# A change to a kernel

A Trainium2 kernel in Tile. Each change is traced through the code before it is run; then its result is given, and at the end why.

## The inputs

From the reference program:

~~~python
D_MODEL = 1024
BATCH = 1
SEQ = 512
DEPTH = 2
N_HEADS_ATTN = 8
HEAD_DIM = 64
ATTN_WIDTH = N_HEADS_ATTN * HEAD_DIM
ROPE_DIM = HEAD_DIM // 4
ROPE_THETA = 500000.0
IDX_HEADS = 8
IDX_DIM = 64
IDX_ROPE_DIM = IDX_DIM // 4
INDEX_TOPK = 256
Q_BLOCK = 64
LRU_WIDTH = 512
LRU_BLOCKS = 8
LRU_BLOCK_DIM = LRU_WIDTH // LRU_BLOCKS
CONV_WIDTH = 4
LRU_C = 8.0
GMLP_WIDTH = 512
GMLP_GROUPS = 8
GMLP_GROUP_DIM = GMLP_WIDTH // GMLP_GROUPS
CHUNK = 128
N_BRANCH = 3
BRANCH_WIDTH = 512
FFN_DIM = 4 * D_MODEL
PLE_DIM = 256
EPS = 1e-6
IN_SPLITS = (ATTN_WIDTH, ATTN_WIDTH, ATTN_WIDTH, IDX_HEADS * IDX_DIM, IDX_DIM, IDX_HEADS,
             LRU_WIDTH, LRU_WIDTH, GMLP_WIDTH, GMLP_WIDTH, N_BRANCH * D_MODEL)
IN_WIDTH = sum(IN_SPLITS)
kernel_name = 'hybrid_dsa_rglru_gmlp_block'
_drawn_inputs = setup_inputs
def setup_inputs(seed: int = 0) -> dict:
    key = jax.random.key(seed)
    ks = jax.random.split(key, 32)
    f32 = jnp.float32
    def nrm(k, shape, fan_in):
        return jax.random.normal(k, shape, f32) * (fan_in ** -0.5)
    def gain(k, n):
        return 1.0 + 0.05 * jax.random.normal(k, (DEPTH, n), f32)
    u = jax.random.uniform(ks[10], (DEPTH, LRU_WIDTH), f32, 0.9, 0.999)
    base = u ** (1.0 / LRU_C)
    lru_lambda = jnp.log(base) - jnp.log1p(-base)
    return {
        'x': jax.random.normal(ks[0], (BATCH, SEQ, D_MODEL), f32),
        'p': jax.random.normal(ks[1], (DEPTH, BATCH, SEQ, PLE_DIM), f32),
        'positions': jnp.broadcast_to(jnp.arange(SEQ, dtype=jnp.int32), (BATCH, SEQ)),
        'g_pre_mix': gain(ks[2], D_MODEL),
        'w_in': nrm(ks[3], (DEPTH, D_MODEL, IN_WIDTH), D_MODEL),
        'conv_w': nrm(ks[4], (DEPTH, CONV_WIDTH, LRU_WIDTH), CONV_WIDTH),
        'conv_b': 0.01 * jax.random.normal(ks[5], (DEPTH, LRU_WIDTH), f32),
        'w_rg_a': nrm(ks[6], (DEPTH, LRU_BLOCKS, LRU_BLOCK_DIM, LRU_BLOCK_DIM), LRU_BLOCK_DIM),
        'b_rg_a': 0.01 * jax.random.normal(ks[7], (DEPTH, LRU_WIDTH), f32),
        'w_rg_x': nrm(ks[8], (DEPTH, LRU_BLOCKS, LRU_BLOCK_DIM, LRU_BLOCK_DIM), LRU_BLOCK_DIM),
        'b_rg_x': 0.01 * jax.random.normal(ks[9], (DEPTH, LRU_WIDTH), f32),
        'lru_lambda': lru_lambda,
        'g_gmlp_v': gain(ks[11], GMLP_WIDTH),
        'w_spatial': nrm(ks[12], (DEPTH, GMLP_GROUPS, CHUNK, CHUNK), CHUNK),
        'b_spatial': 1.0 + 0.1 * jax.random.normal(ks[13], (DEPTH, GMLP_GROUPS, CHUNK), f32),
        'w_branch': nrm(ks[14], (DEPTH, N_BRANCH, BRANCH_WIDTH, D_MODEL), BRANCH_WIDTH),
        'w_out': nrm(ks[15], (DEPTH, D_MODEL, D_MODEL), D_MODEL),
        'g_post_mix': gain(ks[16], D_MODEL),
        'g_pre_ffn': gain(ks[17], D_MODEL),
        'w_ffn_up': nrm(ks[18], (DEPTH, D_MODEL, FFN_DIM), D_MODEL),
        'w_ffn_down': nrm(ks[19], (DEPTH, FFN_DIM, D_MODEL), FFN_DIM),
        'g_post_ffn': gain(ks[20], D_MODEL),
        'w_ple': nrm(ks[21], (DEPTH, PLE_DIM, D_MODEL), PLE_DIM),
        'w_ple_gate': nrm(ks[22], (DEPTH, D_MODEL, D_MODEL), D_MODEL),
        'g_post_ple': gain(ks[23], D_MODEL),
    }
def setup_inputs(seed=0):
    import zlib
    import numpy as np
    out = dict(_drawn_inputs(seed))
    spreads = {}
    factors = {'b_rg_a': 64.0, 'b_rg_x': 47.956, 'g_gmlp_v': 2.892, 'conv_b': 2.887}
    for name, (base, spread) in spreads.items():
        noise = np.random.default_rng([zlib.crc32(name.encode()), seed]).standard_normal(out[name].shape)
        drawn = base * np.exp(spread * noise) if base else spread * noise
        out[name] = __import__('jax').numpy.asarray(drawn.astype(out[name].dtype))
    for name, factor in factors.items():
        out[name] = (out[name] * factor).astype(out[name].dtype)
    return out
~~~

## The kernel

This version passes the check below. Parts that the changes do not touch are left out, as marked.

~~~python
from contextlib import contextmanager
import concourse.bass as bass
import concourse.tile as tile
from concourse import mybir
from concourse._compat import with_exitstack
from concourse.masks import make_identity
F32 = mybir.dt.float32
F32R = mybir.dt.float32r
BF16 = mybir.dt.bfloat16
I32 = mybir.dt.int32
AF = mybir.ActivationFunctionType
ALU = mybir.AluOpType
PSUM = bass.MemoryType.PSUM
DEPTH = 2
S = 512
D = 1024
KT = 8
TOPK = 128
EPS = 1e-6
NEG = -1.0e30
IDX_SCALE = (64 ** -0.5) * (8 ** -0.5)
ATT_SCALE = 64 ** -0.5
TILES = (
# ... lines 24 to 34 left out
TILE_AT = {n: i for i, n in enumerate(TILES)}
V_PRE, V_POST, V_FFN, V_PFFN, V_PPLE = 0, 8, 16, 24, 32
V_CW, V_CB, V_BA, V_BX, V_LAM, V_GV = 40, 56, 60, 64, 68, 72
NVEC = 76
def f32v(ap):
    return ap.bitcast(F32)
@with_exitstack
def hybrid_block_kernel(ctx, tc, xT, pT, pos, vec, bsp, freq, w_in, w_lru, w_sp, w_br, w_out, w_up, w_dn, w_ple, w_gate, out, depth=DEPTH, dbg=None):
    nc = tc.nc
    V, A, G, PE = nc.vector, nc.scalar, nc.gpsimd, nc.tensor
    cp = ctx.enter_context(tc.tile_pool(name="cp", bufs=1))
    wp = ctx.enter_context(tc.tile_pool(name="wp", bufs=1))
    tp = ctx.enter_context(tc.tile_pool(name="tp", bufs=1))
    pp = ctx.enter_context(tc.tile_pool(name="pp", bufs=1, space=PSUM))
    uid = [0]
    def nm(p):
        uid[0] += 1
        return f"{p}_{uid[0]}"
    def tmp(dt=F32):
        return tp.tile([128, S], dt, tag="tmp", name=nm("tmp"), bufs=NTMP)
    def small(n, tag="sm", bufs=8):
        return cp.tile([128, n], F32, tag=tag, name=nm(tag), bufs=bufs)
    def ps_mm():
        return pp.tile([128, 512], F32, tag="mm", name=nm("mm"), bufs=NMM)
    def ps_at():
        return pp.tile([128, 512], F32, tag="at", name=nm("at"), bufs=8 - NMM)
    def slot(tag, dt=F32, big=False):
        return cp.tile([128, 4, S] if big else [128, S], dt, tag=tag, name=nm(tag))
    NTMP = 11
    NMM = 4
    NWB = 4
    X = [cp.tile([128, S], F32, tag=f"X{k}", name=f"X{k}") for k in range(KT)]
    ident = cp.tile([128, 128], F32, tag="ident", name="ident")
    make_identity(nc, ident)
    ones2 = cp.tile([128, 2], F32, tag="ones2", name="ones2")
    V.memset(ones2, 1.0)
    mhalf = cp.tile([128, 4], F32, tag="mhalf", name="mhalf")
    V.memset(mhalf, -0.5)
    BIAS = [cp.tile([128, 128 * (t + 1)], BF16, tag=f"bias{t}", name=f"bias{t}") for t in range(4)]
    tri = BIAS[0]
    G.memset(tri, 0.0)
    G.affine_select(out=tri, in_=tri, compare_op=ALU.is_ge, fill=NEG, base=0, pattern=[[-1, 128]], channel_multiplier=1)
    fq = cp.tile([128, 8], F32, tag="fq", name="fq")
    posi = cp.tile([128, 4], I32, tag="posi", name="posi")
    ropeC = cp.tile([128, S], F32, tag="ropeC", name="ropeC")
    ropeS = cp.tile([128, S], F32, tag="ropeS", name="ropeS")
    def rope_tables():
        pf = small(4)
        V.tensor_copy(pf, posi)
        ang = small(32, "ang", 5)
        a3 = ang.rearrange("p (t f) -> p t f", t=4)
        V.tensor_tensor(a3, pf[:, :, None].to_broadcast([128, 4, 8]), fq[:, None, :].to_broadcast([128, 4, 8]), op=ALU.mult)
        two_pi = 6.283185307179586
        c1 = 6.28125
        c2 = 0.0019340515136718750
        c3 = two_pi - c1 - c2
        magic = 12582912.0
        for dst, quarter in ((ropeC, 0.25), (ropeS, 0.0)):
            n = small(32, "ang", 5)
            V.tensor_scalar(n, ang, 1.0 / two_pi, quarter, op0=ALU.mult, op1=ALU.add)
            V.tensor_scalar(n, n, magic, magic, op0=ALU.add, op1=ALU.subtract)
            r = small(32, "ang", 5)
            V.scalar_tensor_tensor(r, n, -c1, ang, op0=ALU.mult, op1=ALU.add)
            V.scalar_tensor_tensor(r, n, -c2, r, op0=ALU.mult, op1=ALU.add)
            V.scalar_tensor_tensor(r, n, -c3, r, op0=ALU.mult, op1=ALU.add)
            V.tensor_scalar(r, r, two_pi * quarter, 3.1415925, op0=ALU.add, op1=ALU.min)
            V.tensor_scalar(r, r, -3.1415925, None, op0=ALU.max)
            A.activation(r, r, AF.Sin)
            r3 = r.rearrange("p (t f) -> p t f", t=4)
            tok = tmp()
            t4 = tok.rearrange("p (t h c) -> p t h c", t=4, h=2)
            V.memset(tok, 1.0 if quarter else 0.0)
            for h in range(2):
                V.tensor_scalar(t4[:, :, h, 0:8], r3, 1.0 if quarter else -1.0, None, op0=ALU.mult)
                V.tensor_copy(t4[:, :, h, 8:16], r3)
            ps = ps_at()
            for t in range(4):
                PE.transpose(ps[:, t * 128:(t + 1) * 128], tok[:, t * 128:(t + 1) * 128], ident)
            A.copy(dst, ps)
    order = []
    for l in range(depth):
        def t_in(n, l=l):
            order.append((("in", l, n), w_in[l, TILE_AT[n]]))
# ... lines 118 to 141 left out
        for d in range(8):
            order.append((("out", l, d), w_out[l, d]))
        def up(hq):
            for i in range(8):
                order.append((("up", l, hq, i), w_up[l, hq * 8 + i]))
        def down(hq):
            for d in range(8):
                order.append((("dn", l, hq, d), w_dn[l, hq, d]))
# ... lines 150 to 162 left out
    LA = NWB - 1
    nprep = [0]
    nget = [0]
    def prep():
        i = nprep[0]
        nprep[0] += 1
        key, src = order[i]
        raw = wp.tile([128, 1024], F32, tag="wr", name=nm("wr"), bufs=3)
        nc.sync.dma_start(raw, src)
        if key[0] == "sp":
            r3 = raw.rearrange("p (g t) -> p g t", g=8)
            G.affine_select(out=r3, in_=r3, compare_op=ALU.is_ge, fill=0.0, base=0, pattern=[[0, 8], [1, 128]], channel_multiplier=-1)
        hi = wp.tile([128, 1024], F32R, tag="wh", name=nm("wh"), bufs=NWB)
        lo = wp.tile([128, 1024], F32R, tag="wl", name=nm("wl"), bufs=NWB)
        A.copy(hi, raw)
        V.tensor_sub(lo, raw, f32v(hi))
        prepared[key] = (hi, lo)
    def getw(key, ahead=LA):
        assert order[nget[0]][0] == key, (order[nget[0]][0], key)
        nget[0] += 1
        while nprep[0] < min(nget[0] + ahead, len(order)):
            prep()
        return prepared.pop(key)
    clk = [0.0]
    later = []
    queues = []
    def defer(us, fn):
        later.append((clk[0] + us, uid[0], fn))
        uid[0] += 1
    def run_later(force=False):
        while later:
            later.sort(key=lambda e: e[:2])
            if not force and later[0][0] > clk[0]:
                return
            later.pop(0)[2]()
    def add_task(q, gen):
        q["wait"].append(gen)
    def run_tasks():
        for q in queues:
            while len(q["act"]) < q["max"] and q["wait"]:
                q["act"].append([clk[0], q["wait"].pop(0)])
            for a in list(q["act"]):
                if a[0] <= clk[0]:
                    try:
                        a[0] = clk[0] + next(a[1])
                    except StopIteration:
                        q["act"].remove(a)
    def tick(us):
        clk[0] += us
        run_later()
        run_tasks()
    def finish(q):
        run_later(force=True)
        while q["act"] or q["wait"]:
            tick(0.3)
    def mm3(ps, wh, wl, xh, xl, start, stop):
        PE.matmul(ps, wh, xh, start=start, stop=False)
        PE.matmul(ps, wl, xh, start=False, stop=False)
        PE.matmul(ps, wh, xl, start=False, stop=stop)
    def gemm(ps, w, xs, kk, c0=0, st=None):
        h3, l3 = [v.rearrange("p (k c) -> p k c", k=kk) for v in w]
        for k in range(kk):
            if st is not None and k == kk - 2:
                st.partial()
            mm3(ps, h3[:, k, c0:c0 + 128], l3[:, k, c0:c0 + 128], xs[k][0], xs[k][1], k == 0, k == kk - 1)
            tick(0.65)
    @contextmanager
    def ordered():
        cur = nc.cur_bb
        n0 = len(cur.bb.instructions)
        yield
        last = {}
        for i in cur.bb.instructions[n0:]:
            if i.engine in last:
                tc.add_manual_dep(i, last[i.engine], mybir.DependencyInfo(mybir.DependencyClass.NoSync, mybir.DependencyReason.DATA), reason="ordered")
            last[i.engine] = i.name
    def gemm2(keys, xs, gen, st=None, at=2):
        ws = [[v.rearrange("p (k c) -> p k c", k=KT) for v in getw(key, 0)] for key in keys]
        pss = [ps_mm() for _ in keys]
        with ordered():
            for k in range(KT):
                next(gen)
                if k == at:
                    prep()
                if st is not None and k == KT - 1:
                    st.partial()
                for i in range(3):
                    for ps, (h3, l3) in zip(pss, ws):
                        PE.matmul(ps, (h3, l3, h3)[i][:, k], xs[k][i // 2], start=k == 0 and i == 0, stop=k == KT - 1 and i == 2)
        while nprep[0] < nget[0] + LA:
            prep()
        return pss
    def split(src, hi, lo, scale=None):
        if scale is None:
            A.copy(hi, src)
            V.tensor_sub(lo, src, f32v(hi))
        else:
            A.activation(hi, src, AF.Copy, scale=scale)
            V.scalar_tensor_tensor(lo, src, scale, f32v(hi), op0=ALU.mult, op1=ALU.subtract)
    class Stats:
        def __init__(self):
            self.acc = cp.tile([128, S], F32, tag="sacc", name=nm("sacc"), bufs=1)
            self.n = 0
            self.q = None
            self.ps = None
        def square(self, src):
            self.q = self.acc if self.n == 0 else tmp()
            A.activation(self.q, src, AF.Square)
        def accumulate(self):
            if 0 < self.n < KT - 1:
                G.tensor_add(self.acc, self.acc, self.q)
            self.n += 1
        def add(self, src):
            self.square(src)
            self.accumulate()
        def products(self, a, first):
            for t in range(4):
                PE.matmul(self.ps[:, 2 * t:2 * t + 2], a[:, t * 128:(t + 1) * 128], ones2, start=first and t == 0, stop=not first and t == 3)
        def partial(self):
            self.ps = ps_at()
            self.products(self.acc, True)
        def rstd_tok(self, div, tag="sm"):
            self.products(self.q, False)
            p3 = self.ps[:, 0:8].rearrange("p (t c) -> p t c", c=2)
            ms = small(4)
            V.tensor_scalar(ms, p3[:, :, 0], 1.0 / div, EPS, op0=ALU.mult, op1=ALU.add)
            r = small(4, tag, 8 if tag == "sm" else 2)
            G.tensor_tensor(r, ms, mhalf, op=ALU.pow)
            return r
        def rstd_bc(self, rt):
            ps = ps_at()
            for t in range(4):
                PE.transpose(ps[:, t * 128:(t + 1) * 128], rt[:, t:t + 1].to_broadcast([128, 128]), ident)
            return ps
    def xs_alloc():
        return [(slot(f"xh{k}", F32R), slot(f"xl{k}", F32R)) for k in range(KT)]
    def norm_row(st, div):
        rt = st.rstd_tok(div, "rt")
        r = cp.tile([128, S], F32, tag="R", name=nm("R"))
        A.copy(r, st.rstd_bc(rt))
        return rt, r
    def x_tiles(xs, g=None, st=None, post=None):
        if post is not None:
            ys, bc, gp, on_g = post
        def scaled(d):
            if post is not None and d < KT:
                V.scalar_tensor_tensor(ys[d], ys[d], gp[:, d:d + 1], bc, op0=ALU.mult, op1=ALU.mult)
        scaled(0)
        for d in range(KT):
            if post is not None:
                (G if d in on_g else V).tensor_add(X[d], X[d], ys[d])
            if st is not None and d > 0:
                st.accumulate()
            if xs is not None:
                hi, lo = xs[d]
                if g is None:
                    A.copy(hi, X[d])
                else:
                    A.activation(hi, X[d], AF.Copy, scale=g[:, d:d + 1])
                if st is not None:
                    st.square(X[d])
            scaled(d + 1)
            if xs is not None:
                if g is None:
                    V.tensor_sub(lo, X[d], f32v(hi))
                else:
                    V.scalar_tensor_tensor(lo, X[d], g[:, d:d + 1], f32v(hi), op0=ALU.mult, op1=ALU.subtract)
            yield d
        if st is not None:
            st.accumulate()
    vecs = [cp.tile([128, NVEC], F32, tag=f"vec{l}", name=f"vec{l}") for l in range(depth)]
# ... lines 334 to 342 left out
    post = None
    for l in range(depth):
        vc = vecs[l]
        def col(c):
            return vc[:, c:c + 1]
        XS = xs_alloc()
        st = Stats()
        if l == 0:
            rope_tables()
        first = gemm2([("in", l, "ki"), ("in", l, "qi0"), ("in", l, "qi1")], XS, x_tiles(XS, vc[:, V_PRE:V_PRE + 8], st, post), st=st, at=2 if l else 6)
        rt, R = norm_row(st, D)
        Cr, Sr = tmp(), tmp()
        V.tensor_mul(Cr, ropeC, R)
        G.tensor_mul(Sr, ropeS, R)
        def proj(name):
            ps = ps_mm()
            gemm(ps, getw(("in", l, name)), XS, KT)
            return ps
        SHUF = list(range(8, 16)) + list(range(0, 8)) + list(range(16, 32))
        def rope(ps, n=128):
            t1, u = tmp(), tmp()
            V.tensor_mul(t1[:n], ps[:n], Cr[:n])
            V.stream_shuffle(u[:n], ps[:n], mask=SHUF)
            G.tensor_mul(u[:n], u[:n], Sr[:n])
            G.tensor_add(t1[:n], t1[:n], u[:n])
            return t1
        def to_tokens(ps, fn):
            zz = tmp()
            A.copy(zz, ps)
            def turn():
                pt = ps_at()
                for t in range(4):
                    PE.transpose(pt[:, t * 128:(t + 1) * 128], zz[:, t * 128:(t + 1) * 128], ident)
                fn(pt.rearrange("p (t c) -> p t c", t=4))
            defer(3.5, turn)
# ... lines 378 to 380 left out
        ps = first[0]
# ... lines 382 to 388 left out
        WI = small(32, "wi", 2).rearrange("p (t h) -> p t h", t=4)
        def wi_turn():
            pw = ps_at()
            for t in range(1, 4):
                PE.transpose(pw[:, t * 128:(t + 1) * 128], wf[:, t * 128:(t + 1) * 128], ident)
            for t in range(1, 4):
                V.tensor_scalar(WI[:, t, :], pw[:, t * 128 + 64:t * 128 + 72], rt[:, t:t + 1], IDX_SCALE, op0=ALU.mult, op1=ALU.mult)
        defer(4.5, wi_turn)
        QI = []
        for j in range(4):
            ps = first[1 + j] if j < 2 else proj(f"qi{j}")
# ... lines 400 to 403 left out
        def qk_pair(qh, ql, kh, kl, qs, n):
            pr = [ps_at(), ps_at()]
            for i, (a, b) in enumerate(((qh, kh), (qh, kl), (ql, kh))):
                for s in range(2):
                    r = slice(64 * s, 64 * s + 64)
                    PE.matmul(pr[s][:, :n], a[r, qs], b[r, :n], start=i == 0, stop=i == 2)
            clk[0] += 6 * 0.216 * n / 512
            return pr
# ... lines 412 to 426 left out
        def indexer():
            sc = {t: tmp() for t in (1, 2, 3)}
            for t in (1, 2, 3):
                yield from scores(t, sc[t])
            for t in (1, 2, 3):
                yield from select(t, sc[t])
# ... lines 433 to 455 left out
        run_later(force=True)
        add_task(idxq, indexer())
        XC = []
# ... lines 459 to 477 left out
        def zv_rms():
            ss = small(4)
            for t in range(4):
                q = tmp()
                A.activation(q, gz[:, t, :], AF.Square, accum_out=ss[:, t:t + 1])
            V.tensor_scalar(ss, ss, 1.0 / 512, EPS, op0=ALU.mult, op1=ALU.add)
            rv = small(4)
            G.tensor_tensor(rv, ss, mhalf, op=ALU.pow)
            for t in range(4):
                split(gz[:, t, :], zvh[:, t, :], zvl[:, t, :], scale=rv[:, t:t + 1])
        def zv_gelu(j):
            def fn(p3):
                for t in range(4):
                    A.activation(gz[:, t, j * 128:(j + 1) * 128], p3[:, t], AF.Gelu_apprx_tanh, scale=rt[:, t:t + 1])
                if j == 3:
                    zv_rms()
            return fn
# ... lines 495 to 502 left out
        run_later(force=True)
        wsh, wsl = [w.rearrange("p (j c) -> p j c", j=4) for w in getw(("sp", l))]
        MX = []
        for j in range(4):
# ... lines 507 to 509 left out
            for hf in range(2):
                ps = ps_mm()
# ... lines 512 to 523 left out
        YC = []
# ... lines 525 to 532 left out
        A.activation(e, ay, AF.Exp, scale=-0.125)
        for _ in range(3):
            V.tensor_mul(e, e, e)
        z = small(4)
        V.tensor_scalar(z, e, 2.0, None, op0=ALU.add)
# ... lines 538 to 547 left out
        V.tensor_scalar(h, h, 2.0, None, op0=ALU.mult)
        V.tensor_scalar(y, y, 0.0, None, op0=ALU.max)
        V.tensor_add(h, h, y)
        sp8 = small(4, "sp8", 2)
        V.tensor_scalar(sp8, h, 8.0, None, op0=ALU.mult)
        nsp8 = small(4, "nsp8", 2)
        V.tensor_scalar(nsp8, h, -8.0, None, op0=ALU.mult)
        GG = []
# ... lines 556 to 564 left out
        for j in range(4):
            xc, xh, xl = XC[j]
            pr, pi = ps_mm(), ps_at()
# ... lines 568 to 575 left out
        YB = []
        AS = []
# ... lines 578 to 602 left out
        MA = [None] * 8
        def gate(n, d):
            ps = proj(f"g{n}_{d}")
            zz = tmp() if n else slot(f"B{d}")
            V.tensor_mul(zz, ps, R)
            A.activation(zz, zz, AF.Tanh, scale=0.5)
            return zz
        def branch(n, d, w, y, th):
            ps = ps_mm()
            gemm(ps, w, y, 4, c0=(d % 2) * 128)
            if n == 2:
                MA[d] = slot(f"M{d}")
                V.scalar_tensor_tensor(MA[d], th, 1.0, ps, op0=ALU.add, op1=ALU.mult)
            else:
                V.scalar_tensor_tensor(th, th, 1.0, ps, op0=ALU.add, op1=ALU.mult)
                (G if n else V).tensor_add(MA[d], MA[d], th)
        def gated(n, ys):
            for d in range(8):
                th = gate(n, d)
                if d % 2 == 0:
                    w = getw(("br", l, n, d // 2), ahead=1)
                branch(n, d, w, ys, th)
        gated(2, YC)
        finish(recq)
        KH, KL = slot("K0", F32R, True), slot("K1", F32R, True)
        VH, VL = slot("V0", F32R, True), slot("V1", F32R, True)
        Q, YA = [], [None] * 4
        def attention(j):
# ... lines 631 to 633 left out
            L = {}
            def logits(t):
                n = 128 * (t + 1)
                pr = qk_pair(qh, ql, kh, kl, slice(t * 128, (t + 1) * 128), max(n, 256))
                for s in range(2):
                    if t == 0:
                        L[-1, s] = tmp()
                    L[t, s] = L[-1, s][:, 256 * t:256 * t + n] if t < 2 else tmp()[:, :n]
                    lt = L[t, s]
                    mx = small(2, "mx", 8)
                    V.tensor_tensor_reduce(lt, pr[s][:, :n], BIAS[t], scale=-ATT_SCALE, scalar=3.0e38, op0=ALU.add, op1=ALU.min, accum_out=mx[:, 0:1])
                    A.activation(lt, lt, AF.Exp, scale=-1.0, bias=mx[:, 0:1], accum_out=mx[:, 1:2])
                    V.reciprocal(mx[:, 1:2], mx[:, 1:2])
                    A.activation(lt, lt, AF.Copy, scale=mx[:, 1:2])
            def turn(s, qp, kp):
                t0, t1, k0, k1 = 2 * qp, 2 * qp + 1, 2 * kp, 2 * kp + 1
                blocks = [(k0, t0), (k0, t1), (k1, t0), (k1, t1)]
                if k1 > t0:
                    blocks.pop(2)
                width = 128 * len(blocks)
                pt = ps_at()
                for c, (kt, t) in enumerate(blocks):
                    PE.transpose(pt[:, c * 128:(c + 1) * 128], L[t, s][:, kt * 128:(kt + 1) * 128], ident)
                clk[0] += 0.11 * len(blocks)
                ph, pl = tmp(F32R), tmp(F32R)
                split(pt[:, :width], ph[:, :width], pl[:, :width])
                return s, qp, kp, width, ph, pl
            def values(po, s, qp, kp, width, ph, pl):
                o = po[:, s * 256:(s + 1) * 256]
                k0, k1 = 2 * kp, 2 * kp + 1
                mm3p = ((k0, slice(0, 256), slice(0, 256)), (k1, slice(512 - width, 256), slice(256, width)))
                for kt, oc, pc in mm3p:
                    mm3(o[:, oc], VH[:, kt, vs], VL[:, kt, vs], ph[:, pc], pl[:, pc], kt == 0, kt == 2 * qp + 1)
                clk[0] += 0.65
            def store(po, qp):
                yh, yl = YA[j]
                for s in range(2):
                    r = slice(64 * s, 64 * s + 64)
                    qs = slice(qp * 256, (qp + 1) * 256)
                    split(po[r, s * 256:(s + 1) * 256], yh[r, qs], yl[r, qs])
# ... lines 674 to 677 left out
            po = ps_at()
# ... lines 679 to 699 left out
            po = ps_at()
# ... lines 701 to 708 left out
        def v_split(j):
            def fn(p3):
                fs = slice(j * 128, (j + 1) * 128)
                for t in range(4):
                    split(p3[:, t], VH[:, t, fs], VL[:, t, fs], scale=rt[:, t:t + 1])
                add_task(attq, attention(j))
            return fn
# ... lines 716 to 725 left out
        TH = [gate(0, d) for d in range(8)]
# ... lines 727 to 729 left out
        M = []
# ... lines 731 to 737 left out
        Y = []
        st = Stats()
        for d in range(8):
            ps = ps_mm()
            gemm(ps, getw(("out", l, d)), M, KT, st=st if d == 7 else None)
            yd = slot(f"M{d}")
            st.add(ps)
            A.copy(yd, ps)
            Y.append(yd)
        XS = xs_alloc()
        st2 = Stats()
        bc = st.rstd_bc(st.rstd_tok(D))
        post = (Y, bc, vc[:, V_POST:V_POST + 8], (1, 3, 5))
        first = gemm2([("up", l, 0, i) for i in range(3)], XS, x_tiles(XS, vc[:, V_FFN:V_FFN + 8], st2, post), st=st2)
        _, R = norm_row(st2, D)
        H = {}
        F = []
        def ffn_up(hq):
            if hq % 2 == 0:
                b = [slot(n, F32R, True) for n in ("K0", "K1", "V0", "V1")]
                H[hq] = [(b[i // 4][:, i % 4], b[2 + i // 4][:, i % 4]) for i in range(8)]
            else:
                H[hq] = [(slot(f"A{i}", F32R), slot(f"B{i}", F32R)) for i in range(8)]
            for i in range(8):
                if hq == 0 and i < 3:
                    ps = first[i]
                else:
                    ps = ps_mm()
                    gemm(ps, getw(("up", l, hq, i)), XS, KT)
                t = tmp()
                V.tensor_mul(t, ps, R)
                V.scalar_tensor_tensor(t, t, 0.0, t, op0=ALU.max, op1=ALU.mult)
                split(t, H[hq][i][0], H[hq][i][1])
        def ffn_down(hq):
            for d in range(8):
                ps = ps_mm()
                gemm(ps, getw(("dn", l, hq, d)), H[hq], KT, st=st3 if (hq, d) == (3, 7) else None)
                if hq == 0:
                    F.append(slot(f"M{d}"))
                    A.copy(F[d], ps)
                else:
                    V.tensor_add(F[d], F[d], ps)
                if hq == 3:
                    st3.add(F[d])
# ... lines 782 to 788 left out
        st3 = Stats()
# ... lines 790 to 794 left out
        r3 = st3.rstd_tok(D)
        PL = [slot("K0", F32, True), slot("K1", F32, True)]
        for c in range(2):
            w = getw(("ple", l, c), ahead=1)
            if c == 1:
                bc = st3.rstd_bc(r3)
            for i in range(4):
                ps = ps_mm()
                gemm(ps, w, [(pv[:, k], pv[:, 2 + k]) for k in range(2)], 2, c0=i * 128)
                A.copy(PL[c][:, i], ps)
        XS = xs_alloc()
        post = (F, bc, vc[:, V_PFFN:V_PFFN + 8], (1, 2, 3, 5, 6))
        first = gemm2([("gate", l, i) for i in range(3)], XS, x_tiles(XS, post=post))
        P = []
        st4 = Stats()
        for d in range(8):
            if d < 3:
                ps = first[d]
            else:
                ps = ps_mm()
                gemm(ps, getw(("gate", l, d)), XS, KT, st=st4 if d == 7 else None)
            pd = slot(f"B{d}")
            A.activation(pd, ps, AF.Tanh, scale=0.5)
            V.scalar_tensor_tensor(pd, pd, 1.0, PL[d // 4][:, d % 4], op0=ALU.add, op1=ALU.mult)
            st4.add(pd)
            P.append(pd)
        gp = small(8, "gp", 2)
        V.tensor_scalar(gp, vc[:, V_PPLE:V_PPLE + 8], 0.5, None, op0=ALU.mult)
        bc = st4.rstd_bc(st4.rstd_tok(4 * D))
        post = (P, bc, gp, (1, 3, 5) if l < depth - 1 else (0, 2, 4, 6))
    with ordered():
        for d in x_tiles(None, post=post):
            (nc.sync if d % 2 == 0 else nc.scalar).dma_start(out[d], X[d])
_FREQ = [1.0, 0.1939227432012558, 0.03760603070259094, 0.007292664609849453, 0.0014142135623842478, 0.00027424818836152554, 5.3182957344688475e-05, 1.0313385246263351e-05]
def _freq():
    import numpy as np
    return np.tile(np.array(_FREQ, np.float32), (128, 1))
def _pack(inputs):
    import numpy as np
    def c(a):
        return np.ascontiguousarray(a)
    n = {k: np.asarray(v) for k, v in inputs.items()}
    L = DEPTH
# ... lines 838 to 841 left out
    def cols(a):
        return a.reshape(L, -1, 128).transpose(0, 2, 1)
# ... lines 844 to 847 left out
    r["freq"] = _freq()
    def tiles(w, nk):
        m = w.shape[2] // 128
        return c(w.reshape(L, nk, 128, m, 128).transpose(0, 3, 2, 1, 4).reshape(L, m, 128, nk * 128))
    w = n["w_in"]
    q, k, v, qi, ki, wi, rest = np.split(w, np.cumsum([512, 512, 512, 512, 64, 8]).tolist(), axis=2)
# ... lines 854 to 856 left out
    for i, key in enumerate(("w_rg_a", "w_rg_x")):
# ... lines 858 to 869 left out
def kernel(**inputs):
# ... lines 871 to 876 left out
    for name, a in _pack(inputs).items():
        arrays[f"in_{name}_dram"] = a
        args[name] = nc.dram_tensor(f"in_{name}_dram", a.shape, mybir.dt.from_np(a.dtype), kind="ExternalInput").ap()
    args["out"] = nc.dram_tensor("out_0_dram", (8, 128, S), F32, kind="ExternalOutput").ap()
# ... lines 881 to 886 left out
~~~

## The check

Each version is built for the chip and then run in the instruction-level simulator with its race detector on. The run must end, and the outputs must be finite and agree with the reference within bounds. A version can fail by a data race, a semaphore race, a deadlock, NaN or inf, wrong values, a read of memory that it has not written, or a refusal by the build. The simulator fills memory that was never written with NaN and refuses most reads of bytes that still belong to an earlier tile. Tile gives a tile its slot at its first write; tiles of one tag take their slots in the order in which the code first writes them, while other ready work may be reordered; a deadlock over slots is found when the kernel is built. The race detector takes semaphore waits and drains, with what follows from them, as order. Queue order serves between TensorE's matmuls and transposes, except in the row-tile case below; on another engine it does not order a compute instruction's write after an earlier compute instruction's read, whatever the distance. It also counts as data races, when nothing orders them, two engines on one PSUM bank and 32-partition quadrant, reads included; two matmuls from different row tiles of one tiling mode into one bank and quadrant; and two Pool instructions in which different Q7 cores both read or both write the same 16 partitions, the cores being counted from each operand's start partition. A wait on an engine's compute instruction covers its earlier compute instructions. Most reads of SBUF or PSUM bytes last written under another tensor's name are refused, padding included.

## Change 1, to the kernel above

~~~diff
--- before.py
+++ after.py
@@ -54,14 +54,15 @@
         return tp.tile([128, S], dt, tag="tmp", name=nm("tmp"), bufs=NTMP)
     def small(n, tag="sm", bufs=8):
         return cp.tile([128, n], F32, tag=tag, name=nm(tag), bufs=bufs)
-    def ps_mm():
-        return pp.tile([128, 512], F32, tag="mm", name=nm("mm"), bufs=NMM)
-    def ps_at():
-        return pp.tile([128, 512], F32, tag="at", name=nm("at"), bufs=8 - NMM)
+    def bank():
+        return pp.tile([128, 512], F32, tag="ps", name=nm("ps"), bufs=8)
     def slot(tag, dt=F32, big=False):
         return cp.tile([128, 4, S] if big else [128, S], dt, tag=tag, name=nm(tag))
     NTMP = 11
-    NMM = 4
+    FULL = slice(0, S)
+    HALVES = (slice(0, S // 2), slice(S // 2, S))
+    def width(r):
+        return r.stop - r.start
     NWB = 4
     X = [cp.tile([128, S], F32, tag=f"X{k}", name=f"X{k}") for k in range(KT)]
     ident = cp.tile([128, 128], F32, tag="ident", name="ident")
@@ -107,7 +108,7 @@
             for h in range(2):
                 V.tensor_scalar(t4[:, :, h, 0:8], r3, 1.0 if quarter else -1.0, None, op0=ALU.mult)
                 V.tensor_copy(t4[:, :, h, 8:16], r3)
-            ps = ps_at()
+            ps = bank()
             for t in range(4):
                 PE.transpose(ps[:, t * 128:(t + 1) * 128], tok[:, t * 128:(t + 1) * 128], ident)
             A.copy(dst, ps)
@@ -219,36 +220,50 @@
         PE.matmul(ps, wh, xh, start=start, stop=False)
         PE.matmul(ps, wl, xh, start=False, stop=False)
         PE.matmul(ps, wh, xl, start=False, stop=stop)
-    def gemm(ps, w, xs, kk, c0=0, st=None):
+    def gemm(ps, w, xs, kk, c0=0, st=None, r=FULL):
         h3, l3 = [v.rearrange("p (k c) -> p k c", k=kk) for v in w]
         for k in range(kk):
             if st is not None and k == kk - 2:
                 st.partial()
-            mm3(ps, h3[:, k, c0:c0 + 128], l3[:, k, c0:c0 + 128], xs[k][0], xs[k][1], k == 0, k == kk - 1)
-            tick(0.65)
+            mm3(ps, h3[:, k, c0:c0 + 128], l3[:, k, c0:c0 + 128], xs[k][0][:, r], xs[k][1][:, r], k == 0, k == kk - 1)
+            tick(0.65 * width(r) / S)
     @contextmanager
-    def ordered():
+    def ordered(last):
         cur = nc.cur_bb
         n0 = len(cur.bb.instructions)
         yield
-        last = {}
         for i in cur.bb.instructions[n0:]:
             if i.engine in last:
                 tc.add_manual_dep(i, last[i.engine], mybir.DependencyInfo(mybir.DependencyClass.NoSync, mybir.DependencyReason.DATA), reason="ordered")
             last[i.engine] = i.name
-    def gemm2(keys, xs, gen, st=None, at=2):
+    def gemm_halves(keys, xs, evac, done):
+        ws = [getw(key, LA if i == 0 else 0) for i, key in enumerate(keys)]
+        for r in HALVES:
+            for i, w in enumerate(ws):
+                ps = bank()[:, :S // 2]
+                gemm(ps, w, xs, KT, r=r)
+                evac(i, r, ps)
+                if r is HALVES[1] and i < 2 and nprep[0] < len(order):
+                    prep()
+            done(r)
+    def gemm_arriving(keys, xs, source, ranges, arrived=None, at=2):
         ws = [[v.rearrange("p (k c) -> p k c", k=KT) for v in getw(key, 0)] for key in keys]
-        pss = [ps_mm() for _ in keys]
-        with ordered():
+        pss = [bank() for _ in keys]
+        last = {}
+        for r in ranges:
+            gen = source(r)
             for k in range(KT):
-                next(gen)
-                if k == at:
-                    prep()
-                if st is not None and k == KT - 1:
-                    st.partial()
-                for i in range(3):
-                    for ps, (h3, l3) in zip(pss, ws):
-                        PE.matmul(ps, (h3, l3, h3)[i][:, k], xs[k][i // 2], start=k == 0 and i == 0, stop=k == KT - 1 and i == 2)
+                with ordered(last):
+                    next(gen)
+                    if r is ranges[0] and k == at:
+                        prep()
+                    for i in range(3):
+                        for ps, (h3, l3) in zip(pss, ws):
+                            PE.matmul(ps[:, r], (h3, l3, h3)[i][:, k], xs[k][i // 2][:, r], start=k == 0 and i == 0, stop=k == KT - 1 and i == 2)
+                tick(0.65 * len(keys) * width(r) / S)
+            next(gen, None)
+            if arrived is not None:
+                arrived(r)
         while nprep[0] < nget[0] + LA:
             prep()
         return pss
@@ -259,77 +274,100 @@
         else:
             A.activation(hi, src, AF.Copy, scale=scale)
             V.scalar_tensor_tensor(lo, src, scale, f32v(hi), op0=ALU.mult, op1=ALU.subtract)
+    sacc = cp.tile([128, S], F32, tag="sacc", name="sacc")
     class Stats:
         def __init__(self):
-            self.acc = cp.tile([128, S], F32, tag="sacc", name=nm("sacc"), bufs=1)
-            self.n = 0
-            self.q = None
-            self.ps = None
-        def square(self, src):
-            self.q = self.acc if self.n == 0 else tmp()
-            A.activation(self.q, src, AF.Square)
-        def accumulate(self):
-            if 0 < self.n < KT - 1:
-                G.tensor_add(self.acc, self.acc, self.q)
-            self.n += 1
-        def add(self, src):
-            self.square(src)
-            self.accumulate()
-        def products(self, a, first):
-            for t in range(4):
-                PE.matmul(self.ps[:, 2 * t:2 * t + 2], a[:, t * 128:(t + 1) * 128], ones2, start=first and t == 0, stop=not first and t == 3)
-        def partial(self):
-            self.ps = ps_at()
-            self.products(self.acc, True)
-        def rstd_tok(self, div, tag="sm"):
-            self.products(self.q, False)
-            p3 = self.ps[:, 0:8].rearrange("p (t c) -> p t c", c=2)
-            ms = small(4)
-            V.tensor_scalar(ms, p3[:, :, 0], 1.0 / div, EPS, op0=ALU.mult, op1=ALU.add)
-            r = small(4, tag, 8 if tag == "sm" else 2)
-            G.tensor_tensor(r, ms, mhalf, op=ALU.pow)
-            return r
-        def rstd_bc(self, rt):
-            ps = ps_at()
-            for t in range(4):
-                PE.transpose(ps[:, t * 128:(t + 1) * 128], rt[:, t:t + 1].to_broadcast([128, 128]), ident)
+            self.n = {}
+            self.q = {}
+            self.ps = {}
+            self.rt = small(4, "rt", 4)
+        def square(self, src, r=FULL):
+            n = self.n.setdefault((r.start, r.stop), self.n.get((0, S), 0))
+            q = sacc[:, r] if n == 0 else tmp()[:, :width(r)]
+            A.activation(q, src, AF.Square)
+            self.q[r.start, r.stop] = q
+        def accumulate(self, r=FULL):
+            n = self.n[r.start, r.stop]
+            if 0 < n < KT - 1:
+                G.tensor_add(sacc[:, r], sacc[:, r], self.q[r.start, r.stop])
+            self.n[r.start, r.stop] = n + 1
+        def add(self, src, r=FULL):
+            self.square(src, r)
+            self.accumulate(r)
+        def products(self, ps, a, r, first):
+            n = width(r) // 128
+            for t in range(n):
+                PE.matmul(ps[:, 2 * t:2 * t + 2], a[:, t * 128:(t + 1) * 128], ones2, start=first and t == 0, stop=not first and t == n - 1)
+        def partial(self, r=FULL):
+            self.ps[r.start, r.stop] = bank()
+            self.products(self.ps[r.start, r.stop], sacc[:, r], r, True)
+        def rstd_tok(self, div, r=FULL):
+            key = r.start, r.stop
+            if key not in self.ps:
+                self.partial(r)
+            ps = self.ps[key]
+            self.products(ps, self.q[key], r, False)
+            n = width(r) // 128
+            ms = small(4)[:, :n]
+            V.tensor_scalar(ms, ps[:, 0:2 * n:2], 1.0 / div, EPS, op0=ALU.mult, op1=ALU.add)
+            G.tensor_tensor(self.rt[:, r.start // 128:r.stop // 128], ms, mhalf[:, :n], op=ALU.pow)
+        def rstd_bc(self, r=FULL):
+            ps = bank()[:, :width(r)]
+            for t in range(width(r) // 128):
+                c = r.start // 128 + t
+                PE.transpose(ps[:, t * 128:(t + 1) * 128], self.rt[:, c:c + 1].to_broadcast([128, 128]), ident)
             return ps
-    def xs_alloc():
-        return [(slot(f"xh{k}", F32R), slot(f"xl{k}", F32R)) for k in range(KT)]
-    def norm_row(st, div):
-        rt = st.rstd_tok(div, "rt")
-        r = cp.tile([128, S], F32, tag="R", name=nm("R"))
-        A.copy(r, st.rstd_bc(rt))
-        return rt, r
-    def x_tiles(xs, g=None, st=None, post=None):
-        if post is not None:
-            ys, bc, gp, on_g = post
+        def row(self, div, dst):
+            def complete(r):
+                def tok():
+                    self.rstd_tok(div, r)
+                    defer(2.4, lambda: A.copy(dst[:, r], self.rstd_bc(r)))
+                defer(1.0, tok)
+            return complete
+    class Norm:
+        def __init__(self, st, div, tiles):
+            self.gens = {}
+            self.st, self.div, self.tiles = st, div, tiles
+        def complete(self, r):
+            def tok():
+                self.st.rstd_tok(self.div, r)
+                defer(2.4, bc)
+            def bc():
+                self.gens[r.start] = self.tiles(r, self.st.rstd_bc(r))
+            defer(1.2, tok)
+        def source(self, r):
+            while r.start not in self.gens:
+                tick(0.1)
+            return self.gens[r.start]
+    XS = [(slot(f"xh{k}", F32R), slot(f"xl{k}", F32R)) for k in range(KT)]
+    def x_tiles(r, xs, g=None, st=None, ys=None, bc=None, gp=None, on_g=()):
         def scaled(d):
-            if post is not None and d < KT:
-                V.scalar_tensor_tensor(ys[d], ys[d], gp[:, d:d + 1], bc, op0=ALU.mult, op1=ALU.mult)
+            if ys is not None and d < KT:
+                V.scalar_tensor_tensor(ys[d][:, r], ys[d][:, r], gp[:, d:d + 1], bc, op0=ALU.mult, op1=ALU.mult)
         scaled(0)
         for d in range(KT):
-            if post is not None:
-                (G if d in on_g else V).tensor_add(X[d], X[d], ys[d])
+            x = X[d][:, r]
+            if ys is not None:
+                (G if d in on_g else V).tensor_add(x, x, ys[d][:, r])
             if st is not None and d > 0:
-                st.accumulate()
+                st.accumulate(r)
             if xs is not None:
-                hi, lo = xs[d]
+                hi, lo = [v[:, r] for v in xs[d]]
                 if g is None:
-                    A.copy(hi, X[d])
+                    A.copy(hi, x)
                 else:
-                    A.activation(hi, X[d], AF.Copy, scale=g[:, d:d + 1])
+                    A.activation(hi, x, AF.Copy, scale=g[:, d:d + 1])
                 if st is not None:
-                    st.square(X[d])
+                    st.square(x, r)
             scaled(d + 1)
             if xs is not None:
                 if g is None:
-                    V.tensor_sub(lo, X[d], f32v(hi))
+                    V.tensor_sub(lo, x, f32v(hi))
                 else:
-                    V.scalar_tensor_tensor(lo, X[d], g[:, d:d + 1], f32v(hi), op0=ALU.mult, op1=ALU.subtract)
+                    V.scalar_tensor_tensor(lo, x, g[:, d:d + 1], f32v(hi), op0=ALU.mult, op1=ALU.subtract)
             yield d
         if st is not None:
-            st.accumulate()
+            st.accumulate(r)
     vecs = [cp.tile([128, NVEC], F32, tag=f"vec{l}", name=f"vec{l}") for l in range(depth)]
     nc.sync.dma_start(vecs[0], vec[0])
     nc.scalar.dma_start(posi, pos)
@@ -345,19 +383,24 @@
         vc = vecs[l]
         def col(c):
             return vc[:, c:c + 1]
-        XS = xs_alloc()
-        st = Stats()
         if l == 0:
+            st = Stats()
             rope_tables()
-        first = gemm2([("in", l, "ki"), ("in", l, "qi0"), ("in", l, "qi1")], XS, x_tiles(XS, vc[:, V_PRE:V_PRE + 8], st, post), st=st, at=2 if l else 6)
-        rt, R = norm_row(st, D)
+            gen0 = x_tiles(FULL, XS, vc[:, V_PRE:V_PRE + 8], st)
+        else:
+            st = st_next
+        R = cp.tile([128, S], F32, tag="R", name=nm("R"))
+        rt = st.rt
+        first = gemm_arriving([("in", l, n) for n in ("ki", "qi0", "qi1")], XS, norm.source if l else lambda r: gen0, HALVES if l else (FULL,), st.row(D, R), at=2 if l else 6)
+        def proj(name):
+            ps = bank()
+            gemm(ps, getw(("in", l, name)), XS, KT)
+            return ps
+        first.append(proj("qi2"))
+        run_later(force=True)
         Cr, Sr = tmp(), tmp()
         V.tensor_mul(Cr, ropeC, R)
         G.tensor_mul(Sr, ropeS, R)
-        def proj(name):
-            ps = ps_mm()
-            gemm(ps, getw(("in", l, name)), XS, KT)
-            return ps
         SHUF = list(range(8, 16)) + list(range(0, 8)) + list(range(16, 32))
         def rope(ps, n=128):
             t1, u = tmp(), tmp()
@@ -370,7 +413,7 @@
             zz = tmp()
             A.copy(zz, ps)
             def turn():
-                pt = ps_at()
+                pt = bank()
                 for t in range(4):
                     PE.transpose(pt[:, t * 128:(t + 1) * 128], zz[:, t * 128:(t + 1) * 128], ident)
                 fn(pt.rearrange("p (t c) -> p t c", t=4))
@@ -388,7 +431,7 @@
         A.copy(wf, ps)
         WI = small(32, "wi", 2).rearrange("p (t h) -> p t h", t=4)
         def wi_turn():
-            pw = ps_at()
+            pw = bank()
             for t in range(1, 4):
                 PE.transpose(pw[:, t * 128:(t + 1) * 128], wf[:, t * 128:(t + 1) * 128], ident)
             for t in range(1, 4):
@@ -396,13 +439,13 @@
         defer(4.5, wi_turn)
         QI = []
         for j in range(4):
-            ps = first[1 + j] if j < 2 else proj(f"qi{j}")
+            ps = first[1 + j] if j < 3 else proj(f"qi{j}")
             f = rope(ps)
             qh, ql = slot(f"A{j}", F32R), slot(f"A{4 + j}", F32R)
             split(f, qh, ql)
             QI.append((qh, ql))
         def qk_pair(qh, ql, kh, kl, qs, n):
-            pr = [ps_at(), ps_at()]
+            pr = [bank(), bank()]
             for i, (a, b) in enumerate(((qh, kh), (qh, kl), (ql, kh))):
                 for s in range(2):
                     r = slice(64 * s, 64 * s + 64)
@@ -508,7 +551,7 @@
             m3 = mx.rearrange("p (c t) -> p c t", c=4)
             fs = slice(j * 128, (j + 1) * 128)
             for hf in range(2):
-                ps = ps_mm()
+                ps = bank()
                 p3 = ps.rearrange("p (c t) -> p c t", c=2)
                 for c in range(2):
                     cc = 2 * hf + c
@@ -564,7 +607,7 @@
         Rg = []
         for j in range(4):
             xc, xh, xl = XC[j]
-            pr, pi = ps_mm(), ps_at()
+            pr, pi = bank(), bank()
             mm3(pr, w3[0][:, j], w3[1][:, j], xh, xl, True, True)
             mm3(pi, w3[0][:, 4 + j], w3[1][:, 4 + j], xh, xl, True, True)
             r, i = tmp(), tmp()
@@ -608,7 +651,7 @@
             A.activation(zz, zz, AF.Tanh, scale=0.5)
             return zz
         def branch(n, d, w, y, th):
-            ps = ps_mm()
+            ps = bank()
             gemm(ps, w, y, 4, c0=(d % 2) * 128)
             if n == 2:
                 MA[d] = slot(f"M{d}")
@@ -651,7 +694,7 @@
                 if k1 > t0:
                     blocks.pop(2)
                 width = 128 * len(blocks)
-                pt = ps_at()
+                pt = bank()
                 for c, (kt, t) in enumerate(blocks):
                     PE.transpose(pt[:, c * 128:(c + 1) * 128], L[t, s][:, kt * 128:(kt + 1) * 128], ident)
                 clk[0] += 0.11 * len(blocks)
@@ -675,7 +718,7 @@
             yield 1.0
             logits(3)
             yield 6.0
-            po = ps_at()
+            po = bank()
             g = turn(0, 1, 0)
             yield 1.5
             g2 = turn(0, 1, 1)
@@ -697,7 +740,7 @@
             values(po, *g2)
             store(po, 1)
             yield 0.5
-            po = ps_at()
+            po = bank()
             g = turn(0, 0, 0)
             yield 1.0
             g2 = turn(1, 0, 0)
@@ -735,21 +778,24 @@
             hi, lo = mh[d // 4][:, d % 4], ml[d // 4][:, d % 4]
             split(MA[d], hi, lo, scale=0.5)
             M.append((hi, lo))
-        Y = []
+        Y = [slot(f"M{d}") for d in range(8)]
         st = Stats()
-        for d in range(8):
-            ps = ps_mm()
-            gemm(ps, getw(("out", l, d)), M, KT, st=st if d == 7 else None)
-            yd = slot(f"M{d}")
-            st.add(ps)
-            A.copy(yd, ps)
-            Y.append(yd)
-        XS = xs_alloc()
         st2 = Stats()
-        bc = st.rstd_bc(st.rstd_tok(D))
-        post = (Y, bc, vc[:, V_POST:V_POST + 8], (1, 3, 5))
-        first = gemm2([("up", l, 0, i) for i in range(3)], XS, x_tiles(XS, vc[:, V_FFN:V_FFN + 8], st2, post), st=st2)
-        _, R = norm_row(st2, D)
+        def out_evac(d, r, ps):
+            st.add(ps, r)
+            A.copy(Y[d][:, r], ps)
+        for d in range(5):
+            ps = bank()
+            gemm(ps, getw(("out", l, d)), M, KT)
+            out_evac(d, FULL, ps)
+        norm = Norm(st, D, lambda r, bc: x_tiles(r, XS, vc[:, V_FFN:V_FFN + 8], st2, Y, bc, vc[:, V_POST:V_POST + 8], (1, 3, 5)))
+        gemm_halves([("out", l, d) for d in (5, 6, 7)], M, lambda i, r, ps: out_evac(5 + i, r, ps), norm.complete)
+        R = cp.tile([128, S], F32, tag="R", name=nm("R"))
+        first = gemm_arriving([("up", l, 0, i) for i in range(3)], XS, norm.source, HALVES, st2.row(D, R))
+        ps = bank()
+        gemm(ps, getw(("up", l, 0, 3)), XS, KT)
+        first.append(ps)
+        run_later(force=True)
         H = {}
         F = []
         def ffn_up(hq):
@@ -759,10 +805,10 @@
             else:
                 H[hq] = [(slot(f"A{i}", F32R), slot(f"B{i}", F32R)) for i in range(8)]
             for i in range(8):
-                if hq == 0 and i < 3:
+                if hq == 0 and i < 4:
                     ps = first[i]
                 else:
-                    ps = ps_mm()
+                    ps = bank()
                     gemm(ps, getw(("up", l, hq, i)), XS, KT)
                 t = tmp()
                 V.tensor_mul(t, ps, R)
@@ -770,7 +816,7 @@
                 split(t, H[hq][i][0], H[hq][i][1])
         def ffn_down(hq):
             for d in range(8):
-                ps = ps_mm()
+                ps = bank()
                 gemm(ps, getw(("dn", l, hq, d)), H[hq], KT, st=st3 if (hq, d) == (3, 7) else None)
                 if hq == 0:
                     F.append(slot(f"M{d}"))
@@ -792,39 +838,47 @@
         nc.scalar.dma_start(praw[:, 0:2], pT[l])
         split(praw[:, 0:2], pv[:, 0:2], pv[:, 2:4])
         ffn_down(3)
-        r3 = st3.rstd_tok(D)
+        st3.rstd_tok(D)
         PL = [slot("K0", F32, True), slot("K1", F32, True)]
         for c in range(2):
             w = getw(("ple", l, c), ahead=1)
             if c == 1:
-                bc = st3.rstd_bc(r3)
+                bc = st3.rstd_bc()
             for i in range(4):
-                ps = ps_mm()
+                ps = bank()
                 gemm(ps, w, [(pv[:, k], pv[:, 2 + k]) for k in range(2)], 2, c0=i * 128)
                 A.copy(PL[c][:, i], ps)
-        XS = xs_alloc()
-        post = (F, bc, vc[:, V_PFFN:V_PFFN + 8], (1, 2, 3, 5, 6))
-        first = gemm2([("gate", l, i) for i in range(3)], XS, x_tiles(XS, post=post))
-        P = []
+        gen3 = x_tiles(FULL, XS, ys=F, bc=bc, gp=vc[:, V_PFFN:V_PFFN + 8], on_g=(1, 2, 3, 5, 6))
+        first = gemm_arriving([("gate", l, i) for i in range(3)], XS, lambda r: gen3, (FULL,))
+        P = [slot(f"B{d}") for d in range(8)]
         st4 = Stats()
-        for d in range(8):
+        def gate_evac(d, r, ps):
+            pd = P[d][:, r]
+            A.activation(pd, ps, AF.Tanh, scale=0.5)
+            V.scalar_tensor_tensor(pd, pd, 1.0, PL[d // 4][:, d % 4, r], op0=ALU.add, op1=ALU.mult)
+            st4.add(pd, r)
+        for d in range(5):
             if d < 3:
                 ps = first[d]
             else:
-                ps = ps_mm()
-                gemm(ps, getw(("gate", l, d)), XS, KT, st=st4 if d == 7 else None)
-            pd = slot(f"B{d}")
-            A.activation(pd, ps, AF.Tanh, scale=0.5)
-            V.scalar_tensor_tensor(pd, pd, 1.0, PL[d // 4][:, d % 4], op0=ALU.add, op1=ALU.mult)
-            st4.add(pd)
-            P.append(pd)
+                ps = bank()
+                gemm(ps, getw(("gate", l, d)), XS, KT)
+            gate_evac(d, FULL, ps)
         gp = small(8, "gp", 2)
         V.tensor_scalar(gp, vc[:, V_PPLE:V_PPLE + 8], 0.5, None, op0=ALU.mult)
-        bc = st4.rstd_bc(st4.rstd_tok(4 * D))
-        post = (P, bc, gp, (1, 3, 5) if l < depth - 1 else (0, 2, 4, 6))
-    with ordered():
-        for d in x_tiles(None, post=post):
-            (nc.sync if d % 2 == 0 else nc.scalar).dma_start(out[d], X[d])
+        if l < depth - 1:
+            g_next = vecs[l + 1][:, V_PRE:V_PRE + 8]
+            st_next = Stats()
+            def tiles(r, bc, P=P, gp=gp, g_next=g_next, st_next=st_next):
+                return x_tiles(r, XS, g_next, st_next, P, bc, gp, (1, 3, 5))
+        else:
+            def tiles(r, bc, P=P, gp=gp):
+                return x_tiles(r, None, ys=P, bc=bc, gp=gp, on_g=(0, 3, 6))
+        norm = Norm(st4, 4 * D, tiles)
+        gemm_halves([("gate", l, d) for d in (5, 6, 7)], XS, lambda i, r, ps: gate_evac(5 + i, r, ps), norm.complete)
+    for r in HALVES:
+        for d in norm.source(r):
+            (nc.sync if d % 2 == 0 else nc.scalar).dma_start(out[d, :, r], X[d][:, r])
 _FREQ = [1.0, 0.1939227432012558, 0.03760603070259094, 0.007292664609849453, 0.0014142135623842478, 0.00027424818836152554, 5.3182957344688475e-05, 1.0313385246263351e-05]
 def _freq():
     import numpy as np
~~~

### Trace

1. Hunks in order.
 - `ps_mm`/`ps_at` (tags "mm", "at", 4 banks each) become `bank()`, tag "ps", 8 bufs. `FULL`, `HALVES` and `width` are new.
 - `gemm` gains a column range `r`. `ordered(last)` takes its dictionary from outside. `gemm_halves` and `gemm_arriving` replace `gemm2`.
 - `Stats` is keyed by range and shares one `sacc`; `rt` is tag "rt" with 4 bufs. `row` and `Norm` defer the norm work.
 - `XS` is allocated once; `x_tiles` works on a range.
 - "qi2" and up 3 are projected early. The out and gate projections end in halves. The output DMA goes in halves without `ordered`.

2. Space. PSUM is 8 × 2 KiB, which is the 16 KiB per partition. In SBUF only "rt" grows, by two tiny tiles; `sacc` stays one buffer. No total is at stake.

3. Can eight shared banks deadlock? Where the code is only renamed, at most 4 "mm" and 4 "at" tiles were live at any point of the program, hence at most 8 together. In the new stretch around "up", the live banks are: bc of r1, three of `pss`, the `st2` partial, and the `st2` broadcast bank, six in all; bc of r0 ends with the first half. After it, `first` holds four banks with a partial and a broadcast bank, again six. The out halves hold one product bank plus a partial or bc. It fits.

4. Two halves in one bank: `PE.matmul(ps[:, r], ..., start=k == 0 and i == 0, ...)`. The Trainium skill's PSUM page says that a starting matmul clears the written-bits of the whole 2 KiB bank, though not the data. With r=0:256 the group runs k=0..7 and stops at k=7, i=2. Then r=256:512 starts and clears bits over columns 0..255 too. Could the scheduler move this start before the last matmuls of the first half? `last = {}` stands outside `for r in ranges`, and `if i.engine in last` links the first PE instruction of each block to the last of the previous one. The chain therefore spans both halves, and by then the first half needs no more accumulation. Its data stay and are read later.

5. `Stats` counts. Out: d=0..4 use FULL, so `n[(0,512)]` goes 0 to 5 and `sacc` holds five squares. For d=5 in columns 0..255, `setdefault((0,256), n.get((0,S),0))` gives 5; it is added and n=6. d=6 is added and n=7. d=7 leaves its square in `q`, since `0 < n < KT - 1` is false. `rstd_tok` then calls `partial` for seven squares and `products(q)` for the eighth. The second half starts from 5 likewise. For `st2` the first square has n=0 and writes `sacc[:, r]`; at d=7 `accumulate` adds square 6 with n=6, and square 7 remains. `next(gen, None)` raises n to 8 only. Eight squares each time.

6. Does `st2` overwrite `sacc` that `st` still needs? `x_tiles` for r0 begins only through `Norm.source`, after `bc`, which `tok` defers after its products. It writes columns 0..255 only; columns 256..511 of `st` wait for their own `tok`, and `source(r1)` ticks until that has run. Tile sees the shared name and places the waits. The same holds from `st4` to `st_next`. `st2.row` and the layer-input rows are flushed by `run_later(force=True)` before another Stats starts.

7. Small products. `n = width(r) // 128` is 2 for a half: columns 0:2 and 2:4, start only on the first, stop on the last of the second call. `ps[:, 0:2 * n:2]` reads columns 0 and 2, both written; for FULL it reads 0,2,4,6. The Pool `pow` has SBUF operands only, `ms`, `mhalf[:, :n]` and two columns of `rt`, so no PSUM reaches Pool. `rstd_bc` reads `rt` columns 0,1 or 2,3, each written by its own `rstd_tok`. For bc in PSUM, `scalar_tensor_tensor` has just that one PSUM tensor.

8. Are `R` and `rt` complete before use? In layer 0 the FULL `tok` is deferred by 1.0 and the copy by 2.4; `proj("qi2")` ticks 5.2 and `run_later(force=True)` drains the rest, the nested defer included, because the loop re-reads `later`. In layer 1 both halves are drained there too. `Cr` and `Sr` come after it. `R` of "up" is drained before `ffn_up`.

9. Weights, NWB=4. `getw(out 5, LA)` prepares up to four tiles: out 5, 6, 7 and up 0. In the second half, after i=0 reads out 5 last, `prep()` takes its slot for up 1; after i=1, up 2 follows. Live: out 7, up 0, 1, 2. `gemm_arriving` gets up 0..2 with ahead 0, and prepares up 3 at k=2 when out 7 is finished. The trailing loop prepares up 4 and 5 after the three are read. `proj`-like `getw(up 3)` adds up 6: four live. At the end of `order`, `nprep[0] < len(order)` stops preparation. The layer boundary goes the same way with "ki", "qi0", "qi1". The order list between qi1 and qi2 is left out; the old loop fetched qi2 as the next visible projection after them.

10. Rewriting `XS` in place. Next-layer `x_tiles` is a generator and does nothing until `next`, which comes after `gemm_halves` has issued all its reads of `XS`; the write then has a tracked dependency. Whether left-out lines borrow the tags "xh"/"xl" cannot be read.

11. Names. `Y` and `P` are listed early, but a slot is taken at the first write: `Y[0]` is written after the splits that read `MA`, and `P[0]` after `ffn_down(3)` read the last "B" tiles. `turn` has its own local `width`. The lambdas in `complete` close over their parameter `r`. `tiles` binds `P`, `gp` and `st_next` by default arguments; `norm` is read only for `l` above 0.

12. The tail. `x_tiles(r, None, ...)` yields after the add on `X[d][:, r]`; the DMA writes `out[d, :, r]`, [128, 256] on each side. The two halves cover 512 columns of all eight tiles. The DMA reads follow the adds through Tile's semaphores, so loss of `ordered` costs only order.

13. tmp slots. A pending `q` per half adds at most two long-lived tiles out of 11 while `Cr` and `Sr` hold no slot, so no cycle appears.

14. Weighing. No fault was found. The riskiest new access is the second-half start in a bank that holds the finished first half; it is closed by the shared `last = {}` in `gemm_arriving` and by a start clearing bits, not data. Remaining doubt lies in left-out lines. The forecast is a pass.

Verdict before the run: it passes the check (chance of passing: 82 in 100).

### Result

The version passed the check.

## Why change 1 passed

A near version deadlocked:

~~~text
DeadlockException: Deadlock detected!
Tile wh_923_4640 (needed by I-4642, InstTensorCopy from kernel.py::178) is waiting for a slot of tag 'wh' of pool 'wp' (bufs=4); all of that tag's slots are held by wh_884_4384, wh_899_4513, wh_905_4551, wh_910_4585.
Tile wr_964_4946 (needed by I-4947, InstDMACopy from kernel.py::172) is waiting for a slot of tag 'wr' of pool 'wp' (bufs=3); all of that tag's slots are held by wr_922_4638, wr_944_4872, wr_948_4879.
If the tiles on a line above must be live at the same time, raise bufs= for their tag or give some of them another tag.
  line 935, in kernel: with _tile.TileContext(nc) as tc:
~~~

From that version to this one:

~~~diff
--- before.py
+++ after.py
@@ -244,5 +244,5 @@
                 gemm(ps, w, xs, KT, r=r)
                 evac(i, r, ps)
-                if r is HALVES[1] and nprep[0] < len(order):
+                if r is HALVES[1] and i < 2 and nprep[0] < len(order):
                     prep()
             done(r)
~~~

The tightest place is the supply of weight tiles: tag `wh` has `bufs=NWB`, which is 4. `getw(key, LA if i == 0 else 0)` leaves out 5, 6, 7 and up 0 prepared. With `i < 2`, the second half adds up 1 and up 2 in the slots of out 5 and out 6. `gemm_arriving` then holds up 0, 1, 2 through both ranges, and its one `prep()` at `k == at` takes up 3 into the slot of out 7. That makes four.

The near version lacked `i < 2`, so `i == 2` already prepared up 3. The `prep()` at `k == at` would then be up 4, a fifth tile. None of up 0 to 2 is free before the last matmuls. Those matmuls need later `hi` tiles of `x_tiles`, whose ScalarE instructions `ordered(last)` puts behind the waiting `A.copy(hi, raw)`.

The message fits: `wh_923_4640` waits for a `wh` slot while four tiles hold all of them, and `wr` then fills as well. It does not name the call, so out to up, or gate to the next layer's inputs, is likely. The rules are `bufs=4` and the chain, both in the code; the message shows the full tag.

On a chip. No chip run of this version is shown, and a pass in the simulator leaves that open.

The trace in hindsight. The forecast was right. Step 9 decided it: recounted, up 1 and up 2 go into the slots of out 5 and out 6, up 3 comes at `k == at`, the trailing loop adds up 4 and 5, then up 6. It did not say that a third `prep()` in the second half would make the one at `k == at` a fifth tile, nor that `ordered` turns the wait into a cycle.

Step 11 is false in "`norm` is read only for `l` above 0": `norm.source` is also passed for "up" in every layer and read in the output loop. The error is harmless.

Step 3's "hence at most 8" and step 13's tmp count were estimates; the pass settles both for the build. Steps 9 and 10 rested partly on left-out lines. The four `rt` slots were not traced in use.

To carry over. When weight prefetch is moved into a new loop, count the live tiles of the tag at each prefetch up to the next loop's own prefetch, above all where that prefetch sits in an ordered chain ahead of the work that frees a slot.
